# A change to a kernel

A Trainium2 kernel in raw Bass. Each change is traced through the code before it is run; then its result is given, and at the end why.

## The inputs

From the reference program:

~~~python
D_MODEL = 1024
BATCH = 1
SEQ = 512
DEPTH = 1
HEAD_DIM = 128
HEADS_PER_GROUP = 4
DILATION_GROUPS = ((128, 1), (512, 4), (2048, 16))
N_GROUPS = 3
ATT_WIDTH = HEADS_PER_GROUP * HEAD_DIM
QKV_WIDTH = N_GROUPS * ATT_WIDTH
BAND_BLOCK = 128
LRU_WIDTH = D_MODEL
LRU_BLOCKS = 16
LRU_BLOCK_DIM = LRU_WIDTH // LRU_BLOCKS
CONV_WIDTH = 4
LRU_C = 8.0
N_BRANCHES = 2
NORM_EPS = 1e-6
NEG_INF = -1e30
SPLIT_SIZES = (QKV_WIDTH, QKV_WIDTH, QKV_WIDTH, ATT_WIDTH, LRU_WIDTH, LRU_WIDTH, N_BRANCHES * D_MODEL)
IN_WIDTH = 3 * QKV_WIDTH + ATT_WIDTH + 2 * LRU_WIDTH + N_BRANCHES * D_MODEL
DEPTH_2 = 2
GRID_W = 64
CTX_LEN = 256
D_MIX = D_MODEL
N_MIXERS = 4
GROUP_W = D_MIX // N_MIXERS
N_PARTS = 10
D_IN = N_PARTS * GROUP_W
CONV_A_K = 31
DIFF_HEADS = 4
DIFF_DQK = GROUP_W // (2 * DIFF_HEADS)
DIFF_DV = 2 * DIFF_DQK
ROPE_HALF = DIFF_DQK // 2
ROPE_BASE = 10000.0
Q_BLOCK = 128
CHUNK = 128
SG_GROUPS = 4
SG_DIM = GROUP_W // SG_GROUPS
CONV_D_K = 3
D_FF = 4 * D_MODEL
def setup_inputs(seed=0):
    out = dict(first_inputs(seed))
    for name, value in second_inputs(seed + 1).items():
        if name != "x":
            out[name + "_2"] = value
    return out
def setup_inputs(seed=0):
    import zlib
    import numpy as np
    out = dict(_drawn_inputs(seed))
    spreads = {}
    factors = {'b_mod': 3.873,
     'g_pre': 3.011,
     'conv_b': 6.335,
     'b_rg': 60.387,
     'b_ig': 48.782,
     'g_post': 3.747,
     'conv_a_b_2': 8.0,
     'ln_a_g_2': 7.551,
     'ln_a_b_2': 64.0,
     'lam_q1_2': 4.619,
     'lam_k1_2': 6.512,
     'lam_q2_2': 8.0,
     'lam_k2_2': 8.0,
     'subln_g_2': 7.421,
     'sg_ln_g_2': 8.0,
     'sg_ln_b_2': 64.0,
     'sg_b_2': 7.877,
     'norm2_g_2': 4.059}
    for name, (base, spread) in spreads.items():
        noise = np.random.default_rng([zlib.crc32(name.encode()), seed]).standard_normal(out[name].shape)
        drawn = base * np.exp(spread * noise) if base else spread * noise
        out[name] = __import__('jax').numpy.asarray(drawn.astype(out[name].dtype))
    for name, factor in factors.items():
        out[name] = (out[name] * factor).astype(out[name].dtype)
    return out
~~~

## The kernel

This version passes the check below. Parts that the changes do not touch are left out, as marked.

~~~python
import math
from contextlib import ExitStack
import numpy as np
import concourse.bass as bass
from concourse import mybir
F32 = mybir.dt.float32
F32R = mybir.dt.float32r
ACT = mybir.ActivationFunctionType
ALU = mybir.AluOpType
AX_X = mybir.AxisListType.X
P = 128
D = 1024
KT = D // P
T = 512
TC = 256
DH = 128
EPS = 1e-6
TX = T + TC
NEG = -1e30
CW = 256
WF = KT * CW
L2 = 2
GW = 256
TAPS_A = 31
FF = 4096
NFB = FF // D
XPA = TX + 60
XPD = TX + 4
# ... lines 29 to 35 stand in the diff
C_GL = C_U + N_U
C_MRG = C_GL + N_GL
C_PA = C_MRG + N_MRG
C_PB = C_PA + N_PA
C_WO = C_PB + N_PB
QK_AT, V_AT, G_AT = (0, 7, 14, 17), (3, 10), (6, 13)
C_L = C_WO + N_WO
N_WIN, N_WOUT, N_FF = 10, 4, 8 * NFB
N_L = N_WIN + N_WOUT + N_FF
N_CHUNKS = C_L + L2 * N_L
M1, M2 = 3 * KT, 6 * KT
N_MV = M1 + L2 * M2
MV_RING = 3
W_RING = 3
N_FIRST = 3
def w_place(n):
    return n if n < 5 else n % W_RING
def mv_tile(t):
    return t // 2 + (0 if t % 2 else KT) if t < 2 * KT else t
def mv_slots():
    slots, t = {}, 2 * KT
    def take(n, count):
        nonlocal t
        slots[n] = range(t, t + count)
        t += count
    for n in range(N_FIRST, C_U):
        take(n, 3 if n in (14, 15) else 2)
# ... lines 63 to 69 left out
    for b in range(NFB):
        for m_ in range(8):
            take(C_L + N_WIN + N_WOUT + 8 * b + m_, 2 if m_ < 4 else 1)
# ... lines 73 to 120 left out
        self.nc, self.base = nc, ceil32(base)
    def at(self, name, shape, kb, dt=F32):
# ... lines 123 to 129 left out
        self.eng, self.sem, self.n = eng, sem, 0
# ... lines 131 to 139 left out
class Side:
    def __init__(self, sem, name, w, st, bc, sd, rs, nt):
# ... lines 142 to 146 left out
        self.scaled, self.high, self.shifted, self.low = (
            sem(f"{name}_{x}") for x in ("scaled", "high", "shifted", "low"))
def tile(ap, i):
    return ap[:, bass.ds(i, 1), :].rearrange("p o t -> p (o t)")
def build(nc, wst, mst, cbt, vec, xrs, xin, cin, gst, cst, msk, rop, row, sgw, sgb, out):
    with ExitStack() as ctx:
        m = Map(nc, nc.sbuf_base)
        def sem(name):
            return ctx.enter_context(nc.semaphore(name))
# ... lines 156 to 165 left out
        cT = m.at("cT", [P, KT, TC], 76)
# ... lines 167 to 199 left out
        banks = ctx.enter_context(nc.psum_tensor("banks", [P, 8, 512], F32))
        acc = banks[:, 0:4, :].rearrange("p (c b) t -> p c (b t)", c=2)
        aux = banks[:, 4:8, :]
        flat = banks[:].rearrange("p a b -> p (a b)")
        ctx_acc = banks[:, 1, :].rearrange("p (c t) -> p c t", c=2)
# ... lines 205 to 212 left out
        def own_bank(n, c):
            if n in (2, 3):
                return aux[:, 2 * c + n - 2, :]
            return acc[:, c, T * (n % 2):T * (n % 2) + T]
# ... lines 217 to 228 left out
        vb = [m.at(f"vb{b}", [P, 3, 4, 2 * P], kb) for b, kb in enumerate((152, 188))]
# ... lines 230 to 239 left out
        ntc = m.at("ntc", [P, 3, TC], 204.84375)
        nsq1 = m.at("nsq1", [P, KT, TC], 152)
        hch = m.at("hch", [P, KT, TC], 128, F32R)
        hcl = m.at("hcl", [P, KT, TC], 136, F32R)
# ... lines 244 to 246 left out
        nsqc = m.at("nsqc", [P, KT, TC], 160)
        nsqm = m.at("nsqm", [P, KT, TC], 136)
# ... lines 249 to 261 left out
        dconv = m.at("dconv", [P, 2, XPD - 2], 174.8125)
# ... lines 263 to 276 left out
        fch = m.at("fch", [P, KT, TC], 176, F32R)
        fcl = m.at("fcl", [P, KT, TC], 184, F32R)
# ... lines 279 to 291 left out
        acc_ready = [sem(f"acc_ready{c}") for c in range(2)]
        acc_free = [sem(f"acc_free{c}") for c in range(2)]
# ... lines 294 to 299 left out
        x_kept, x_again = sem("x_kept"), sem("x_again")
        stacked = [sem(f"stacked{b}") for b in range(2)]
        x_back = [sem(f"x_back{b}") for b in range(2)]
        SX = Side(sem, "x_norm", T, aux[:, 3, 0:4], aux[:, 1, 0:T], sdx, rsx, ntx)
        SC = Side(sem, "c_norm", TC, aux[:, 0, 0:2], aux[:, 2, 0:TC], sdq, rsq, ntc)
        eps_set, coefs = sem("eps_set"), sem("coefs")
        ctx_part, x_part, ctx_free, x_free = (sem(x) for x in ("ctx_part", "x_part", "ctx_free", "x_free"))
        u_tap0, u_done = sem("u_tap0"), sem("u_done")
        g_loaded = [sem(f"g_loaded{s}") for s in range(2)]
        lru_ps, lru_ri, lru_ta, lru_z, lru_sq, lru_out, lru_hi, lru_lo = (
            sem(f"lru_{x}") for x in ("ps", "ri", "ta", "z", "sq", "out", "hi", "lo"))
        lru_e, lru_sp = sem("lru_e"), sem("lru_sp")
        at_s, at_m, at_nm, at_e, at_p, at_t, at_pt, at_o, at_out = (
            sem(f"at_{x}") for x in ("s", "m", "nm", "e", "p", "t", "pt", "o", "out"))
        ath_done, atl_done = sem("ath_done"), sem("atl_done")
        pa_ready, pa_free = sem("pa_ready"), sem("pa_free")
        mix_done, mxh_done, mxl_done = sem("mix_done"), sem("mxh_done"), sem("mxl_done")
        x_done, post_scaled = sem("x_done"), sem("post_scaled")
        ld_ctx, ld_vec = sem("ld_ctx"), sem("ld_vec")
        ld_sg = sem("ld_sg")
        ld_rope, ld_rows = ([sem(f"ld_{x}{l}") for l in range(L2)] for x in ("rope", "rows"))
        lam_s, lam_e = sem("lam_s"), sem("lam_e")
        glu, cx_zero, conv_step = sem("glu"), sem("cx_zero"), sem("conv_step")
        rot, roped = sem("rot"), sem("roped")
        m_mean, m_cen, m_sq, m_st, m_sd, m_rs, m_bc, m_t, m_fin, gelus = (
            sem(f"ln_{x}") for x in ("mean", "cen", "sq", "st", "sd", "rs", "bc", "t", "fin", "gelu"))
        sv_cen, sv_squared, sv_root = (sem(f"sv_{x}") for x in ("cen", "squared", "root"))
# ... lines 327 to 333 stand in the diff
        sg_added = sem("sg_added")
        f_hi, f_sq, f_lo = (sem(f"ff_{x}") for x in ("hi", "sq", "lo"))
        qk_hi, qk_lo = sem("qk_hi"), sem("qk_lo")
        stored = sem("stored")
        n_pre, n_post = Norm(SX, True), Norm(SX, False)
        n_mix, n_ff, c_mix, c_ff = [], [], [], []
        for l in range(L2):
            n_mix.append(Norm(SX, True))
            n_ff.append(Norm(SX, True))
            c_mix.append(Norm(SC, True))
            if l == 0:
                c_ff.append(Norm(SC, True))
        n_fin = Norm(SX, False)
        block = ctx.enter_context(nc.Block())
        def attend(pe, g):
            def scores(u):
                h, r = u // 4, u % 4
                rows_ = slice(r * P, (r + 1) * P)
                qk = qkb[h % 2]
                if r == 0:
                    for c in range(2):
                        pe.wait_ge(acc_free[c], QK_AT[h] + 3)
                pe.wait_ge(at_m, u)
                pe.matmul(at_sc[:, 0:T], qk[:, 0, rows_], qk[:, 3, :], start=True, stop=True)
                for i in (1, 2):
                    o = T + (i - 1) * P
                    last = pe.matmul(at_sc[:, o:o + P], qk[:, i, rows_], qk[:, 3 + i, rows_], start=True, stop=True)
# ... lines 361 to 417 left out
        def layer(pe, l, gemm, norm_sums, norm_spread, wait_low, weights, step):
            X, XC = [(hxh, hxl, 0, T)], [(hxh, hxl, 0, T), (hch, hcl, T, TC)]
            base = C_L + l * N_L
            own = XC if l == 0 else X
# ... lines 422 to 430 left out
            def by_token(n, s, blocks, place, at):
                wh, wl = (w.rearrange("p (k f) -> p k f", k=KT) for w in (whi[s][:], wlo[n % W_RING][:]))
                for i, b in enumerate(blocks):
# ... lines 434 to 440 left out
            def scores(v):
# ... lines 442 to 457 left out
                else:
                    for e in range(2):
                        for i in range(2):
                            o = TC * (2 * e + i)
                            last = pe.matmul(score[:, o:o + TC], st[:, i, (4 + e) * P:(5 + e) * P], st[:, 2 + i, T:TX],
# ... lines 463 to 526 left out
            def fill(g):
                for v in range(p.units):
                    if g == p.scores(v):
                        scores(v)
                    if g == p.values(v):
                        values(v)
                    if g == p.turned(v):
                        turn(v)
                if g == p.mean:
                    means()
                if g == p.sums:
                    variances()
                if g == p.spread:
                    spread()
                if g == p.mix:
                    s_mixed()
            for j in range(5):
                rhs = XC if j in (3, 4) or l == 0 and j > 1 else X
                if j == 0:
                    gemm(base, 0, rhs, first=(l == 0), ready=lambda k: wait_low(SX, n_mix[l], k),
                         between={(0, 5): lambda: norm_sums(SC, c_mix[1], nsqm)} if l else {})
                elif j == 1 and l:
                    gemm(base + 1, 1, rhs, between={(0, 1): lambda: norm_spread(SC, c_mix[1])})
                elif j == 3:
                    wait_low(SC, c_mix[l], KT - 1)
                    gemm(base + 3, 1, rhs, between={(0, 3): lambda: rotated(0, base + 2)})
                elif j == 4:
                    weights(base + 4)
                    for c in range(2):
                        pe.wait_ge(acc_free[c], base + 4)
                        by_token(base + 4, 0, (3 * c, 3 * c + 1, 3 * c + 2),
                                 lambda b: acc[:, c, CW * (b - 3 * c):CW * (b - 3 * c) + CW],
                                 lambda i: rotated(1, base + 3) if (c, i) == (0, 3) else None).then_inc(acc_ready[c], 1)
                else:
                    gemm(base + j, j % 2, rhs)
            for j in range(5, N_WIN):
                n = base + j
                weights(n)
                if j == 5:
                    per = 3 if l == 0 else 2
                    def at(i):
                        if (c, i) == (0, 2 * per):
                            pe.wait_ge(acc_free[1], n)
                        if i % per == 0:
                            fill(8 * c + i // per)
                    for c in range(2):
                        pe.wait_ge(acc_free[c], n)
                        by_token(n, 1, (2 * c, 2 * c + 1, 4 + c)[:per],
                                 lambda b: acc[:, c, CW * (b % 2):CW * (b % 2) + CW] if b < 4 else ctx_acc[:, b - 4, :],
# ... lines 576 to 588 stand in the diff
            def o_turned(c):
                pe.wait_ge(o_n, 2 * l + c + 1)
                pe.wait_ge(q_on, u0 + p.units)
                for j in range(nj):
                    last = pe.transpose(y_att[c][:, j * P:(j + 1) * P], onat[:, j, c * P:(c + 1) * P], ident)
# ... lines 594 to 600 stand in the diff
            C = XC[1:]
            if l == 0:
                weights(n)
                for c in range(2):
                    pe.wait_ge(acc_free[c], n)
                    for k in range(KT):
                        last = step(n, 1, k, c, C)
                    last.then_inc(ctx_part, 1)
                for c in range(2):
                    for k in range(KT):
                        if (c, k) == (0, 4):
                            norm_sums(SC, c_ff[0], nsqc)
                        if (c, k) == (1, 0):
                            norm_spread(SC, c_ff[0])
                        last = step(n, 1, k, c, X)
                    last.then_inc(acc_ready[c], 1)
                n += 1
                weights(n)
                for k in range(KT):
                    if k == 4:
                        norm_sums(SX, n_ff[0], nsq2)
                    wait_low(SC, c_ff[0], k)
                    for c in range(2):
                        if k == 0:
                            pe.wait_ge(ctx_free, c + 1)
                        step(n, 0, k, c, C)
                norm_spread(SX, n_ff[0])
                for k in range(KT):
                    wait_low(SX, n_ff[0], k)
                    for c in range(2):
                        if k == 0:
                            pe.wait_ge(acc_free[c], n)
                        last = step(n, 0, k, c, X)
                        if k == KT - 1:
                            last.then_inc(acc_ready[c], 1)
            else:
                gemm(n, 1, own)
                norm_sums(SX, n_ff[l], nsq2)
                norm_spread(SX, n_ff[l])
                gemm(n + 1, 0, own, ready=lambda k: wait_low(SX, n_ff[l], k))
            base += N_WOUT
            hid = [(fxh, fxl, 0, T), (fch, fcl, T, TC)] if l == 0 else [(fxh, fxl, 0, T)]
            for b in range(0, NFB):
                for kind in range(2):
                    for i in range(4):
# ... lines 646 to 648 left out
                        if l == 0 and n == base + N_FF - 1:
                            weights(n)
                            for c in range(2):
                                pe.wait_ge(acc_free[c], n)
                                for k in range(KT):
                                    last = step(n, 1, k, c, hid[:1])
                                last.then_inc(x_part, 1)
                            for c in range(2):
                                for k in range(KT):
                                    if (c, k) == (1, 0):
                                        norm_sums(SX, n_mix[1], nsq3, 1)
                                    last = step(n, 1, k, c, hid[1:])
                                last.then_inc(acc_ready[c], 1)
# ... lines 662 to 666 left out
                        gemm(n, i % 2, hid if kind else own, ready=ready)
        def layer_act(act, l, split, norm_square, norm_root, norm_high, mod_shift):
            base = C_L + l * N_L
            two = l == 0
            wx = TX if two else T
# ... lines 672 to 676 left out
            def high(b):
                w = TX if two or b else T
                act.wait_ge(roped, 4 * l + 2 * b + 2)
                act.activation(qk_h[b][:, :, 0:w], qk[b][:, :, 0:w], ACT.Copy).then_inc(qk_hi, 1)
            for j, (dst, func) in enumerate(((av, ACT.Copy), (sigt, ACT.Sigmoid), (qk[0], ACT.Copy),
# ... lines 682 to 684 left out
                wj = TX if two or j in (3, 4) else T
                if j > 2:
                    high(j - 3)
                for c in range(2):
                    act.wait_ge(acc_ready[c], n + 1)
                    if j == 2 and two:
                        act.activation(dst[:, c, 0:T], acc[:, c, 0:T], func)
                        ins = act.activation(dst[:, c, T:TX], acc[:, c, T:TX], func, scale=QSCALE)
                    elif j == 1 and two:
                        act.activation(dst[:, c, 0:T], acc[:, c, 0:T], func)
                        ins = act.activation(dst[:, c, T:TX], acc[:, c, TX:TX + TC], func)
                    else:
                        ins = act.activation(dst[:, c, 0:wj], acc[:, c, 0:wj], func)
# ... lines 698 to 705 left out
            def evict(j, c):
                n = base + j
                if j == 5:
                    act.wait_ge(qk_kept[0], 32 * (l + 1))
                    act.wait_ge(stacked[0], 16 * stacks_in(l, 0))
                    act.wait_ge(acc_ready[c], n + 1)
                    if two and c:
                        act.activation(svn[:, 4:6, :], ctx_acc, ACT.Copy).then_inc(ctx_out, 1)
                    act.activation(svn[:, 2 * c:2 * c + 2, :].rearrange("p b f -> p (b f)"), acc[:, c, 0:T], ACT.Copy
                                   ).then_inc(acc_free[c], 1)
                elif j < 8:
# ... lines 717 to 722 left out
                    act.wait_ge(acc_ready[c], n + 1)
                    if two and c:
                        oc = T + (3 if j == 7 else 0)
                        act.activation(dst[:, :, oc:oc + TC], ctx_acc, ACT.Copy).then_inc(ctx_out, 1)
                    act.activation(dst[:, c, o:o + T], acc[:, c, 0:T], ACT.Copy).then_inc(acc_free[c], 1)
# ... lines 728 to 730 left out
            def upto(g):
                while done[0] + 8 < g and done[0] < 80:
                    done[0] += 8
                    evict(5 + (done[0] - 8) // 16, (done[0] - 8) // 8 % 2)
            def exp(v, part):
                upto(p.scores(v))
# ... lines 737 to 741 left out
                pv, w = prob[:, v % 2, :, :], (TX if v % p.per < 4 else TC)
# ... lines 743 to 745 left out
                else:
                    for e in range(2):
                        o = 2 * e + part
                        ins = act.activation(pv[:, part, TC * e:TC * e + TC], score[:, o * TC:o * TC + TC], ACT.Exp,
# ... lines 750 to 752 left out
            def scaled(v):
                upto(p.values(v))
                h, j, z = v // p.per, v % p.per, 4 * (v % 2)
                act.wait_ge(q_o, u0 + v + 1)
                for e in range(1 if j < 4 else 2):
                    ins = act.activation(onat[:, j + e, 64 * h:64 * h + 64], vals[:, 64 * e:64 * e + 64], ACT.Identity,
                                         scale=drs[:, z + 2 * e:z + 2 * e + 1])
                ins.then_inc(q_on, 1)
            def out(v):
                upto(p.turned(v))
                w = TX if v % p.per < 4 else 2 * TC
# ... lines 764 to 767 left out
            def square_o(c):
                act.wait_ge(q_on, u0 + p.units * (c + 1) // 2)
                act.activation(osq[:, 0:nj, :], onat[:, 0:nj, c * P:(c + 1) * P], ACT.Square).then_inc(o_sq, 1)
# ... lines 771 to 775 left out
            def run(v0, v1):
                for part in range(2):
                    exp(v0, part)
                for v in range(v0, v1):
                    if v + 1 < v1:
                        exp(v + 1, 0)
                    if v > v0:
                        scaled(v - 1)
# ... lines 784 to 788 left out
            scaled(p.cut - 1)
            act.wait_ge(acc_free[1], base + 7)
            for j in range(nj):
                ins = act.activation(svn[:, j, :], svn[:, j, :], ACT.Gelu_apprx_tanh, accum_out=sv_sum[:, j:j + 1])
            ins.then_inc(gelus, 1)
            act.activation(ug[:, :, 0:wx], ug[:, :, 0:wx], ACT.Gelu_apprx_tanh).then_inc(gelus, 1)
            upto(p.mean)
            act.wait_ge(m_cen, l + 1)
            act.activation(sqm[:, :, 0:wx], yca[:, :, 0:wx], ACT.Square).then_inc(m_sq, 1)
            act.wait_ge(sv_cen, l + 1)
            for j in range(nj):
                ins = act.activation(svq[:, j, :], svn[:, j, :], ACT.Square, accum_out=sv_sq[:, j:j + 1])
            ins.then_inc(sv_squared, 1)
            square_o(0)
            act.wait_ge(sv_squared, l + 1)
            act.activation(sv_sd[:, 0:nj], sv_sq[:, 0:nj], ACT.Sqrt, bias=epsc, scale=1.0 / GW).then_inc(sv_root, 1)
            upto(p.sums)
            act.wait_ge(m_st, l + 1)
            act.activation(lnd[:, 0:nj], ps_st[:, 0:nj], ACT.Sqrt, bias=epsc, scale=1.0 / GW).then_inc(m_sd, 1)
            root_o(0)
            upto(p.spread)
            def affine(c, src, func, g, b):
                act.activation(src[:, c, 0:wx], src[:, c, 0:wx], func, bias=vcol(b, c, 1), scale=vcol(g, c, 1)
                               ).then_inc(m_fin, 1)
            for c in range(2):
                act.wait_ge(m_t, 2 * l + c + 1)
                affine(c, yca, ACT.Silu, f"lag{l}", f"lab{l}")
            upto(p.mix)
            run(p.cut, p.units)
            upto(89)
# ... lines 819 to 824 stand in the diff
                elif k in (6, 7):
                    act.wait_ge(acc_free[1], base + N_WIN)
                    x, xc = dconv[:, c, 0:T], dconv[:, c, T + 2:T + 2 + TC]
                elif k in (0, 1):
                    act.wait_ge(m_fin, 2 * l + 2)
                    x, xc = yca[:, c, 0:T], yca[:, c, T:TX]
                else:
                    act.wait_ge(o_t, 2 * l + c + 1)
                    x, xc = y_att[c][:, 0:T], y_att[c][:, T:TX]
                ins = act.activation(hxh[:, k, :], x, ACT.Copy)
# ... lines 835 to 849 stand in the diff
                scaled(last)
# ... lines 851 to 859 stand in the diff
                for c in range(2):
                    act.wait_ge(acc_free[c], n + 1)
                    norm_square(SX, xT, nsq2, 2 * j + c)
                    if two:
                        norm_square(SC, cT, nsqc, 2 * j + c)
                split(n + 2)
            n = base + N_WOUT - 1
            act.wait_ge(coefs, 2 * l + 2)
            if two:
                for c in range(2):
                    act.wait_ge(ctx_free, c + 1)
                    norm_square(SC, cT, nsqc, KT - 2 + c)
                norm_root(SC, c_ff[0])
                act.wait_ge(acc_free[0], n + 1)
                norm_square(SX, xT, nsq2, KT - 2)
                for k in range(KT):
                    if k == 5:
                        act.wait_ge(acc_free[1], n + 1)
                        norm_square(SX, xT, nsq2, KT - 1)
                    norm_high(SC, c_ff[0], hch, k, mod_shift(1, k, 1))
            else:
                for c in range(2):
                    act.wait_ge(acc_free[c], n + 1)
                    norm_square(SX, xT, nsq2, KT - 2 + c)
            norm_root(SX, n_ff[l])
            for k in range(KT):
                norm_high(SX, n_ff[l], hxh, k, mod_shift(1, k, 0))
            split(n + 2)
            base += N_WOUT
            def ff(b, end=False):
                for i in range(2):
                    for s in range(2):
                        n = 8 * b + (base + 2 * i + s)
                        for c in range(2):
                            t = 4 * i + 2 * s + c
                            f0 = KT * b + (KT * NFB * l + t)
                            act.wait_ge(acc_ready[c], n + 1)
                            act.wait_ge(f_sq, f0 + 1)
                            act.activation(relu[:, c, 0:wx], acc[:, c, 0:wx], ACT.Relu).then_inc(acc_free[c], 1)
                            act.wait_ge(acc_free[c], n + 1)
                            ins = act.activation(fxh[:, t, :], relu[:, c, 0:T], ACT.Square)
                            if two:
# ... lines 902 to 904 left out
                for i in range(4):
                    if end and i < 3:
                        for c in range(2):
                            act.wait_ge(acc_free[c], 8 * b + base + 4 + i + 1)
                            norm_square(SX, xT, (nsq3, nsqf)[l], 2 * i + c)
                            if two:
# ... lines 911 to 936 left out
        def layer_dve(dve, link, l, split, norm_inverse, norm_scale, modulate, modulation, coefficients):
            base = C_L + l * N_L
            two = l == 0
            wx = TX if two else T
# ... lines 941 to 949 left out
            wc = XPA - 30 if two else T
            p = PLAN[l]
            u0 = p.u0
            for o, w in ((0, 15), (T + 15, 30), (TX + 45, 15))[:3 if two else 2]:
# ... lines 954 to 966 left out
            def low(b):
                w = TX if two or b else T
# ... lines 969 to 985 left out
            for j in range(5):
                n = base + j
                if j == 1:
# ... lines 989 to 992 left out
                    for c in range(2):
                        dve.wait_ge(acc_free[c], n + 1)
                        for o, d, w in ((0, 15, T), (T, T + 45, TC))[:2 if two else 1]:
# ... lines 996 to 1001 left out
                if j == 2:
                    conv(13 if two else 11)
                if j > 2:
                    rotate(j - 3)
                    if j == 4:
                        split(n + 1)
                    low(j - 3)
                    conv((7, 9)[j - 3] if two else 11)
                if j != 3:
                    split(n + 2)
            def cx_pads():
                dve.wait_ge(stacked[0], 16 * stacks_in(l, 0))
                for b in range(2):
                    dve.wait_ge(qk_kept[b], 32 * (l + 1))
                for o, w in ((0, 1), (T + 1, 2), (TX + 3, 1))[:3 if two else 2]:
                    ins = dve.memset(cx[:, :, o:o + w], 0.0)
                ins.then_inc(cx_zero, 1)
            def evict(j, c):
                n = base + j
                if j == 5 and c:
                    cx_pads()
                if j == 8:
                    dve.wait_ge(acc_free[1], n)
                    dve.wait_ge(acc_ready[c], n + 1)
                    if two and c:
                        dve.tensor_tensor(cx[:, :, T + 3:T + 3 + TC], ctx_acc, cx[:, :, T + 3:T + 3 + TC], ALU.mult
                                          ).then_inc(ctx_out, 1)
                    dve.tensor_tensor(cx[:, c, 1:1 + T], acc[:, c, 0:T], cx[:, c, 1:1 + T], ALU.mult
                                      ).then_inc(acc_free[c], 1)
                if j == 9:
                    dve.wait_ge(d_taps, 2 * l + 2)
                    dve.wait_ge(acc_ready[c], n + 1)
                    ins = dve.tensor_tensor(dconv[:, c, 0:T], acc[:, c, 0:T], dconv[:, c, 0:T], ALU.mult)
                    if two and c:
                        ins = dve.tensor_tensor(dconv[:, :, T + 2:T + 2 + TC], ctx_acc, dconv[:, :, T + 2:T + 2 + TC],
                                                ALU.mult)
                    ins.then_inc(acc_free[c], 1)
                if c and j < 8:
                    due[0] = n + 2
            due = [None]
            def weights_due():
                if due[0] is not None:
                    split(due[0])
                due[0] = None
            def short_conv():
                wd = XPD - 2 if two else T
                dve.wait_ge(acc_free[1], base + 9)
                for tap in range(3):
                    for c in range(2):
                        w = vcol(f"cdw{l}", 3 * c + tap, 1)
                        if tap == 0:
                            ins = dve.tensor_scalar(dconv[:, c, 0:wd], cx[:, c, 0:wd], w, None, ALU.mult)
                        else:
                            dve.wait_ge(d_step, 4 * l + 2 * (tap - 1) + c + 1)
                            ins = dve.scalar_tensor_tensor(dconv[:, c, 0:wd], cx[:, c, tap:tap + wd], w,
                                                           dconv[:, c, 0:wd], ALU.mult, ALU.add)
                        ins.then_inc(d_step if tap < 2 else d_taps, 1)
            done = [0]
            def upto(g):
                while done[0] + 8 < g and done[0] < 80:
                    done[0] += 8
                    evict(5 + (done[0] - 8) // 16, (done[0] - 8) // 8 % 2)
            def maxima(v):
                upto(p.scores(v))
                z = 4 * (v % 2)
                dve.wait_ge(q_s, u0 + v + 1)
                if v % p.per < 4:
                    dve.tensor_reduce(dnm[:, z:z + 2], score.rearrange("p (i k) -> p i k", i=2), AX_X, ALU.max,
                                      negate=True).then_inc(q_m, 1)
                else:
                    dve.tensor_reduce(dnm[:, z:z + 4], score[:, 0:4 * TC].rearrange("p (i k) -> p i k", i=4), AX_X,
                                      ALU.max, negate=True).then_inc(q_m, 1)
            def combine(v):
# ... lines 1075 to 1082 left out
                for e in range(2 if ctx_ else 1):
                    o, w = (TC * e, TC) if ctx_ else (0, TX)
# ... lines 1085 to 1105 left out
            def run(v0, v1, more=0, late=()):
                maxima(v0)
                for v in range(v0, v1):
                    if v + 1 < v1:
                        maxima(v + 1)
                    weights_due()
# ... lines 1112 to 1120 left out
            upto(p.mean)
            dve.wait_ge(m_mean, l + 1)
            for c in range(2):
                for o, so, w in ((0, 0, T), (T, T + 30, TC))[:2 if two else 1]:
# ... lines 1125 to 1131 left out
            dve.tensor_tensor(svn[:, 0:nj, :], svn[:, 0:nj, :], by_row(sv_mean), ALU.subtract).then_inc(sv_cen, 1)
            weights_due()
            sub_sums(0)
            dve.wait_ge(sv_root, l + 1)
            link(dve.reciprocal(sv_rs[:, 0:nj], sv_sd[:, 0:nj]))
            dve.tensor_tensor(snat[:, 0:nj, :], svn[:, 0:nj, :], by_row(sv_rs), ALU.mult).then_inc(s_nat, 1)
            upto(p.sums)
            weights_due()
            dve.wait_ge(m_sd, l + 1)
            dve.reciprocal(lnr[:, 0:nj], lnd[:, 0:nj]).then_inc(m_rs, 1)
            upto(p.spread)
            dve.wait_ge(m_bc, l + 1)
            for c in range(2):
                dve.tensor_tensor(yca[:, c, 0:wx], yca[:, c, 0:wx], score[:, 0:wx], ALU.mult).then_inc(m_t, 1)
            upto(p.mix)
            weights_due()
            dve.wait_ge(gelus, 2 * l + 2)
            for i, (c, ps) in enumerate(((1, score), (0, turned))):
                dve.wait_ge(s_mix, 2 * l + i + 1)
                if i:
                    dve.wait_ge(s_out, 2 * l + 1)
                dve.wait_ge(sg_bias, 2 * l + 2)
                dve.scalar_tensor_tensor(tmp[:, 0:wx].rearrange("p (j q) -> p j q", q=P),
                                         ps[:, 0:wx].rearrange("p (j q) -> p j q", q=P), vcol(f"sgg{l}", c, 1),
                                         bsg[:, c:c + 1, :].to_broadcast([P, nj, P]), ALU.mult, ALU.add
                                         ).then_inc(sg_added, 1)
                dve.wait_ge(sg_added, 2 * l + i + 1)
# ... lines 1159 to 1166 stand in the diff
                src = {4: ug, 6: dconv, 0: yca}.get(k - c)
                x = src[:, c, 0:T] if src is not None else y_att[c][:, 0:T]
                o = T + 2 if src is dconv else T
                xc = src[:, c, o:o + TC] if src is not None else y_att[c][:, T:TX]
                dve.wait_ge(y_hi, KT * l + i + 1)
                ins = dve.tensor_tensor(hxl[:, k, :], x, hxh[:, k, :].bitcast(F32), ALU.subtract)
# ... lines 1173 to 1186 stand in the diff
                    g0 = mod2_0 + 2 * (3 * KT * part + 2 * KT) + z
                    x_ = tile(dst, t)
                    ins = dve.scalar_tensor_tensor(x_, acc[:, c, o:o + w], small[:, bass.ds(2 * t + g0, 1)], x_,
                                                   ALU.mult, ALU.add)
                ins.then_inc(done, 1)
            both = (0, 1) if two else (0,)
            base += N_WIN
            dve.wait_ge(x_back[0], 16 * (l + 1))
            dve.wait_ge(x_back[1], 32 + 16 * l)
            for j in range(N_WOUT - 1):
                n = base + j
                for c in range(2):
                    dve.wait_ge(acc_ready[c], n + 1)
                    residual(2 * j + c, c, 0, both, acc_free[c])
                split(n + 2)
            n = base + N_WOUT - 1
            def last_x(c):
                dve.wait_ge(acc_ready[c], n + 1)
                residual(KT - 2 + c, c, 0, (0,), acc_free[c])
            if two:
                for c in range(2):
                    dve.wait_ge(ctx_part, c + 1)
                    residual(KT - 2 + c, c, 0, (1,), ctx_free)
                norm_inverse(SC, c_ff[0])
                last_x(0)
                modulate(SC, c_ff[0], cT, hch, hcl, 1, 1, late={5: lambda: last_x(1)})
# ... lines 1213 to 1222 left out
            def ff(b, end=False):
                for i in range(2):
                    for s in range(2):
                        n = 8 * b + (base + 2 * i + s)
                        for c in range(2):
# ... lines 1228 to 1235 left out
                            if two:
# ... lines 1237 to 1241 left out
                for i in range(4):
                    n = 8 * b + (base + 4 + i)
                    if end and two and i == 3:
# ... lines 1245 to 1248 left out
                        for c in range(2):
                            dve.wait_ge(acc_ready[c], n + 1)
# ... lines 1251 to 1258 left out
                    for c in range(2):
                        dve.wait_ge(acc_ready[c], n + 1)
                        residual(2 * i + c, c, 1, both, acc_free[c])
                    if not (end and (not two and i > 1)):
                        split(n + 2)
                    ff_modulation(b, 4 + i)
                    if end and two and i == 2:
# ... lines 1266 to 1270 left out
        def _(sync):
# ... lines 1272 to 1275 left out
            def load_w(n):
                sync.wait_ge(acc_ready[1], n - W_RING + 1)
# ... lines 1278 to 1294 left out
            sync.wait_ge(acc_ready[1], N_FIRST)
# ... lines 1296 to 1307 left out
            def keep_qk(l, b):
                w = TX if l == 0 or b else T
                if b == 0:
                    sync.wait_ge(x_kept, 16 * (l + 1))
                    sync.wait_ge(SX.low, KT * (n_mix[l].m + 1))
                    sync.wait_ge(SC.scaled, KT * (c_mix[l].m + 1))
                for part, src in enumerate((qk_h[b], qk_l[b])):
# ... lines 1315 to 1322 left out
            def load_stack(l, h):
# ... lines 1324 to 1330 left out
                for b, parts in enumerate(STACKED):
                    w = TX if l == 0 or b else T
                    for i, part in enumerate(parts):
# ... lines 1334 to 1343 left out
            for n in range(N_CHUNKS):
                if n == C_L + N_WIN + N_WOUT:
# ... lines 1346 to 1348 left out
                if n == C_PB:
                    sync.wait_ge(acc_ready[1], C_PB)
# ... lines 1351 to 1371 left out
        def _(pool):
# ... lines 1373 to 1388 left out
            pool.wait_ge(acc_ready[1], C_PB)
# ... lines 1390 to 1416 left out
        def _(pe):
            def gemm(n, s, rhs, first=False, ready=None, between={}, order=tuple(range(KT)), at=None, fill=None):
                weights(n)
                steps = [(k, c) for k in order for c in range(2)] if ready else \
                    [(k, c) for c in range(2) for k in order]
                for k, c in steps:
                    if (c, k) in between:
                        between[c, k]()
                    if fill:
                        fill(n, KT * c + k)
                    if k == order[0] and not first:
# ... lines 1428 to 1430 left out
                    last = step(n, s, k, c, rhs, order, at and (lambda r: at(n, c)))
                    if k == order[-1]:
                        last.then_inc(acc_ready[c], 1)
# ... lines 1434 to 1454 left out
            def step(n, s, k, c, rhs, order=(0, KT - 1), at=None):
                wh = whi[s][:].rearrange("p (k c f) -> p k c f", k=KT, f=P)
                wl = wlo[w_place(n)][:].rearrange("p (k c f) -> p k c f", k=KT, f=P)
                for w, part in ((wh, 0), (wh, 1), (wl, 0)):
                    for r in rhs:
                        o = at(r) if at else acc[:, c, r[2]:r[2] + r[3]]
                        last = pe.matmul(o, w[:, k, c, :], r[part][:, k, :],
                                         start=(k == order[0] and w is wh and part == 0),
                                         stop=(k == order[-1] and w is wl))
                return last
            HX = [(hxh, hxl, 0, T)]
            def fill(n, i):
                attend(pe, 16 * (n - FILLED) + i)
            def gemm_by_token(n, s):
                weights(n)
                wh, wl = (w.rearrange("p (k f) -> p k f", k=KT) for w in (whi[s], wlo[w_place(n)]))
                for c in range(2):
                    if n > N_FIRST:
                        pe.wait_ge(acc_free[c], n - 3 if n < 6 else n - 1)
                    for i in range(2):
                        o = own_bank(n, c)[:, CW * i:CW * i + CW]
                        b = slice(P * (2 * c + i), P * (2 * c + i) + P)
                        for k in range(KT):
                            if k % 2 == 0:
                                fill(n, KT * c + 4 * i + k // 2)
# ... lines 1480 to 1482 left out
                    last.then_inc(acc_ready[c], 1)
# ... lines 1484 to 1486 left out
            for k in range(KT):
                pe.wait_ge(first_lo, k + 1)
                wait_low(SX, n_pre, k)
                for n in range(N_FIRST):
                    for c in range(2):
                        last = step(n, n, k, c, HX, at=lambda r: own_bank(n, c))
                        if k == KT - 1:
                            last.then_inc(acc_ready[c], 1)
            for n in range(N_FIRST, C_MRG):
# ... lines 1496 to 1498 left out
                else:
                    gemm(n, s, HX, at=own_bank, fill=fill)
# ... lines 1501 to 1510 left out
            for j in range(N_PA):
# ... lines 1512 to 1515 left out
                for c in range(4):
# ... lines 1517 to 1527 left out
                    last.then_inc(pa_ready if c < 2 else acc_ready[c % 2], 1)
# ... lines 1529 to 1534 left out
            gemm(C_WO + 2, 0, HX, between={(0, 4): lambda: norm_sums(SC, c_mix[0], nsq1),
# ... lines 1536 to 1540 left out
            for c in range(2):
                pe.wait_ge(acc_free[c], C_L)
                for k in range(KT):
                    wait_low(SC, c_mix[0], k)
                    step(C_L, 0, k, c, [(*hc, T, TC)])
# ... lines 1546 to 1548 left out
            for c in range(2):
                for k in range(KT):
                    step(C_L + 1, 1, k, c, [(*hc, T + TC, TC)])
            norm_sums(SX, n_mix[0], nsq2)
            norm_spread(SX, n_mix[0])
            for l in range(L2):
                layer(pe, l, gemm, norm_sums, norm_spread, wait_low, weights, step)
# ... lines 1556 to 1558 left out
        def _(act):
# ... lines 1560 to 1562 left out
            def split(n):
# ... lines 1564 to 1567 left out
                if n > N_FIRST:
                    act.wait_ge(acc_ready[1], n - 1 if n > 5 else n - 3)
# ... lines 1570 to 1575 left out
            def norm_high(d, q, hi, k, shift):
                act.wait_ge(d.scaled, KT * q.m + k + 1)
# ... lines 1578 to 1614 left out
            def evict(n, c):
                act.wait_ge(acc_ready[c], n + 1)
# ... lines 1617 to 1625 left out
            def u_out(n, c):
                t = 2 * (n - C_U) + c
                act.wait_ge(acc_ready[c], n + 1)
# ... lines 1629 to 1654 left out
            for n in range(C_GL, C_MRG):
                for c in range(2):
                    act.wait_ge(acc_ready[c], n + 1)
# ... lines 1658 to 1661 left out
            def merged(j):
                for c in range(2):
                    act.wait_ge(acc_ready[c], C_MRG + j + 1)
                    act.activation(tile(gates, 2 * j + c), own_bank(C_MRG + j, c), ACT.Sigmoid).then_inc(acc_free[c], 1)
                split(C_MRG + j + 2)
            for j in range(N_MRG):
# ... lines 1668 to 1670 left out
                for g, (dst, b) in enumerate(((r_, "b_rg"), (i_, "b_ig"))):
# ... lines 1672 to 1689 left out
            for j in range(N_WO):
                n = C_WO + j
                for c in range(2):
                    act.wait_ge(acc_ready[c], n + 1)
                    act.activation(in_order(nsq[:, 2 * j + c, :]), by_residue(acc[:, c, 0:T]), ACT.Square
# ... lines 1695 to 1719 left out
        def _(dve):
# ... lines 1721 to 1747 left out
            def norm_scale(d, q, src, k, scale):
# ... lines 1749 to 1752 left out
                dve.scalar_tensor_tensor(d.nt[:, k % 3, :], src[:, k, :], scale, d.bc, ALU.mult, ALU.mult
                                         ).then_inc(d.scaled, 1)
# ... lines 1755 to 1769 left out
            def coefficients(l):
                link(dve.tensor_tensor(mod2, mvc[:], vcol(f"ada_b{l}"), ALU.add))
                for i, g in enumerate(("n1g", "n2g")):
# ... lines 1773 to 1833 left out
            for n in range(N_FIRST, C_GL):
# ... lines 1835 to 1841 left out
                for i in range(16):
                    attend_dve(dve, link, 16 * (n - FILLED) + i)
                    for k, t in enumerate(MV_SLOTS.get(n, ())):
# ... lines 1845 to 1876 left out
            for j in range(N_PA):
                for c in range(4):
                    t = 4 * j + c
                    dve.wait_ge(pa_ready if c < 2 else acc_ready[c % 2], 2 * j + c + 1 if c < 2 else C_PA + j + 1)
# ... lines 1881 to 1887 left out
            for j in range(N_PB):
                n = C_PB + j
                for c in range(2):
                    t = 2 * j + c
                    dve.wait_ge(acc_ready[c], n + 1)
# ... lines 1893 to 1902 left out
            for j in range(N_WO):
                n = C_WO + j
                for c in range(2):
                    dve.wait_ge(SX.squared, KT * n_post.i + 2 * j + c + 1)
                    dve.tensor_copy(in_order(o32[:, 2 * j + c, :]), by_residue(acc[:, c, 0:T])).then_inc(acc_free[c], 1)
# ... lines 1908 to 1944 left out
def layout(inp):
# ... lines 1946 to 1997 left out
    c = np.reshape(inp["ctx_2"][0].T, (KT, P, TC)).transpose(1, 0, 2)
# ... lines 1999 to 2045 left out
~~~

## The check

Each version is built for the chip and then run in the instruction-level simulator with its race detector on. The run must end, and the outputs must be finite and agree with the reference within bounds. A version can fail by a data race, a semaphore race, a deadlock, NaN or inf, wrong values, a read of memory that it has not written, or a refusal by the build. The simulator fills memory that was never written with NaN and refuses most reads of bytes that still belong to an earlier tile.

## Change 1, to the kernel above

~~~diff
--- before.py
+++ after.py
@@ -29,7 +29,7 @@
 CONV_STEPS = 2 * TAPS_A
 QSCALE = 32 ** -0.5
 W_IN_ORDER = (0, 1, 2, 3, 4, 6, 5, 8, 9, 7)
-Y_ORDER = (4, 5, 6, 7, 0, 1, 2, 3)
+Y_ORDER = (4, 5, 0, 1, 6, 7, 2, 3)
 N_ATT, N_U, N_GL, N_MRG, N_PA, N_PB, N_WO = 20, 4, 4, 8, 2, 4, 4
 C_ATT = 0
 C_U = C_ATT + N_ATT
@@ -327,7 +327,7 @@
         s_nat, s_mix, s_out, sg_bias = (sem(x) for x in ("sg_nat", "sg_mix", "sg_out", "sg_bias"))
         pads, d_step, d_taps = sem("pads"), sem("d_step"), sem("d_taps")
         y_hi, y_lo = sem("y_hi"), sem("y_lo")
-        ctx_out = sem("ctx_out")
+        ctx_out, hx_free = sem("ctx_out"), sem("hx_free")
         q_s, q_m, q_e, q_w, q_t, q_pt, q_o, q_on = (
             sem(f"diff_{x}") for x in ("s", "m", "e", "w", "t", "pt", "o", "on"))
         o_sq, o_var, o_sd, o_n, o_t = (sem(f"sub_{x}") for x in ("sq", "var", "sd", "n", "t"))
@@ -576,13 +576,17 @@
                                  at).then_inc(acc_ready[c], 1)
                     continue
                 for c in range(2):
-                    for k in range(KT):
-                        fill(16 * (j - 5) + 8 * c + k)
-                        if k == 0:
+                    tail = j == N_WIN - 1 and c == 1
+                    order = Y_ORDER if tail else tuple(range(KT))
+                    for i, k in enumerate(order):
+                        fill(16 * (j - 5) + 8 * c + i)
+                        if i == 0:
                             pe.wait_ge(acc_free[c], n)
-                        if k == 0 and c == 0 and l == 0:
+                        if i == 0 and c == 0 and l == 0:
                             pe.wait_ge(ctx_out, j - 5)
-                        last = step(n, j % 2, k, c, own, at=lambda r: ctx_acc[:, c, :] if r[2] else acc[:, c, 0:T])
+                        last = step(n, j % 2, k, c, own, order, lambda r: ctx_acc[:, c, :] if r[2] else acc[:, c, 0:T])
+                        if tail and i < 4:
+                            last.then_inc(hx_free, 1)
                     last.then_inc(acc_ready[c], 1)
             for g in range(80, 90):
                 fill(g)
@@ -594,7 +598,7 @@
                 last.then_inc(o_t, 1)
             base += N_WIN
             gemm(base, 0, own, ready=lambda k: pe.wait_ge(y_lo, KT * l + Y_ORDER.index(k) + 1),
-                 between={(0, 0): lambda: o_turned(0), (0, 2): lambda: o_turned(1)}, order=Y_ORDER)
+                 between={(0, 7): lambda: o_turned(0), (0, 2): lambda: o_turned(1)}, order=Y_ORDER)
             for j in range(1, N_WOUT - 1):
                 gemm(base + j, j % 2, own)
             n = base + N_WOUT - 1
@@ -819,6 +823,10 @@
             def y_high(i):
                 k = Y_ORDER[i]
                 c = k % 2
+                if i < 4:
+                    act.wait_ge(hx_free, 4 * l + i + 1)
+                else:
+                    act.wait_ge(acc_ready[1], base + N_WIN)
                 if k in (4, 5):
                     act.wait_ge(s_out, 2 * l + 2)
                     x, xc = ug[:, c, 0:T], ug[:, c, T:TX]
@@ -835,15 +843,14 @@
                 if two:
                     ins = act.activation(hch[:, k, :], xc, ACT.Copy)
                 ins.then_inc(y_hi, 1)
-            act.wait_ge(acc_ready[1], base + N_WIN)
             last = p.units - 1
-            if not two:
-                scaled(last)
-                square_o(1)
             y_high(0)
             y_high(1)
             if two:
                 out(last)
+            else:
+                scaled(last)
+                square_o(1)
             y_high(2)
             y_high(3)
             if two:
@@ -851,9 +858,10 @@
                 square_o(1)
             y_high(4)
             root_o(1)
-            for i in range(5, KT):
-                y_high(i)
+            y_high(5)
             split(base + N_WIN + 1)
+            y_high(6)
+            y_high(7)
             base += N_WIN
             for j in range(N_WOUT - 1):
                 n = base + j
@@ -1159,8 +1167,7 @@
                 dve.tensor_tensor(ug[:, c, 0:wx], tmp[:, 0:wx], ug[:, c, 0:wx], ALU.mult).then_inc(s_out, 1)
             run(p.cut, p.units, late={p.cut: short_conv, p.cut + 1: lambda: split(base + N_WIN),
                                          p.cut + 2: lambda: sub_norm(0)})
-            upto(89)
-            weights_due()
+            upto(80)
             def y_low(i):
                 k = Y_ORDER[i]
                 c = k % 2
@@ -1173,14 +1180,18 @@
                 if two:
                     ins = dve.tensor_tensor(hcl[:, k, :], xc, hch[:, k, :].bitcast(F32), ALU.subtract)
                 ins.then_inc(y_lo, 1)
-            for i in range(4):
-                y_low(i)
+            y_low(0)
+            y_low(1)
+            upto(89)
+            y_low(2)
+            y_low(3)
             sub_sums(1)
             y_low(4)
             sub_norm(1)
-            for i in range(5, KT):
-                y_low(i)
+            y_low(5)
             split(base + N_WIN + 1)
+            y_low(6)
+            y_low(7)
             def residual(t, c, part, segs, done):
                 for z in segs:
                     dst, o, w = ((xT, 0, T), (cT, T, TC))[z]
~~~

### Trace

1. The diff, hunk by hunk.
 - `Y_ORDER` becomes (4,5,0,1,6,7,2,3).
 - A semaphore `hx_free` is added.
 - The loop for j=6..9 runs the last half (j=9, c=1) in `Y_ORDER` and increments `hx_free` after its first four k.
 - `o_turned(0)` moves from (0,0) to (0,7) in the first output gemm.
 - `y_high` waits on `hx_free` for i<4, otherwise on `acc_ready[1]`; the blanket wait on `acc_ready[1]` goes.
 - ACT: for layer 1, `scaled(last)` and `square_o(1)` move behind `y_high(1)`; `split(base + N_WIN + 1)` moves before `y_high(6)`.
 - DVE: `upto(89)` becomes `upto(80)`, `weights_due()` goes, `upto(89)` sits behind `y_low(1)`, and the split moves before `y_low(6)`.

2. The tail half. Does the new order break accumulation? `step` takes `start=(k == order[0] and w is wh and part == 0)` and stop at `order[-1]`. With order (4,...,3), k=4 starts and k=3 stops, both passed through. The increments: i=0..3 carry `hx_free`, and i=7 carries `acc_ready[1]`, so no instruction gets two. Layer 0 ends at 4 and layer 1 at 8, and `4 * l + i + 1` gives 1..4 then 5..8. Only PE increments it. Closed.

3. Does `y_high(0)` overwrite k=4 while PE still reads it? Half c=0 has gone through all k before half c=1. Within c=1, i=0 is k=4, and its increment sits on the last matmul of that step. The Trainium skill states that matmuls start and complete in program order, so the hi, lo and context reads of k=4 are over at `hx_free`=1. The same holds for k=5,0,1. For k=6,7,2,3 the wait is `acc_ready[1]` >= base+10. DVE writes `hxl` after `y_hi`, hence after the same event. Closed.

4. Source data of `y_high`. i=0,1 (k=4,5) wait `s_out` 2l+2; i=2,3 (k=0,1) wait `m_fin` 2l+2; i=4,5 (k=6,7) wait `acc_free[1]` base+10; i=6,7 (k=2,3) wait `o_t` 2l+1 and 2l+2. The DVE map `{4: ug, 6: dconv, 0: yca}.get(k - c)` gives the same sources. Closed.

5. Deadlock over `o_turned`. The gemm with `ready` visits k=4,5,0,1,6,7,2,3. Before k=7 it needs `y_lo` 5, from `y_low(4)`, which needs `y_high(4)`, which needs DVE's eviction of j=9, c=1, placed behind `y_low(1)`. `y_low(1)` needs `hx_free` 2 only. `o_turned(0)` runs before the wait for k=7 and feeds `y_high(6)`. `o_turned(1)` runs before k=2 and needs `o_n` 2l+2 from `sub_norm(1)`, which lies before `y_low(5)`; `root_o(1)` on ACT lies before `y_high(5)`. The split of base+11 waits `acc_ready[1]` >= base+10 on ACT, already reached. No cycle among the printed lines.

6. The DVE eviction count. `while done[0] + 8 < g and done[0] < 80`: `upto(80)` runs until done=72, so nine evictions, the last being index 8, j=9, c=0. `upto(89)` then takes index 9, j=9, c=1. Is a pending split lost with `weights_due()`? `due` is set only for `c and j < 8`, at index 5 at the latest. `short_conv` at p.cut waits `acc_free[1]` >= base+9, which DVE itself supplies at index 7, so index 5 lies earlier, and `run` calls `weights_due()` on every trip. Nothing is pending. Closed.

7. What else did the old place of `upto(89)` order? In layer 0 the last eviction also reads the context: `dve.tensor_tensor(dconv[:, :, T + 2:T + 2 + TC], ctx_acc, ...)`, and the increment after it is `acc_free[1]`. `ctx_acc = banks[:, 1, :]`, that is bank 1, both 256-column halves. The eviction of j=9, c=0 reads only `acc[:, 0, 0:T]`, bank 0, and raises `acc_free[0]` to base+10.

8. Who writes bank 1 next? `gemm(base, 0, own, ready=...)` with `own = XC` in layer 0. Its step passes no `at`, so the place is `acc[:, c, r[2]:r[2] + r[3]]`. `acc` joins banks (0,1) for c=0, so `acc[:, 0, 512:768]` is bank 1, columns 0..255: the bytes of `ctx_acc[:, 0, :]`. The first step is (k=4, c=0), the second (k=4, c=1).

9. What holds the first step back? The condition `if k == order[0] and not first` leads into left-out lines; the loop handles one c at a time, and elsewhere the idiom is `pe.wait_ge(acc_free[c], n)`. For c=0 that means `acc_free[0]` >= base+10, met by the bank-0 eviction. `ready(4)` asks `y_lo` >= 1. Formerly `y_low(0)` followed `upto(89)`, so `y_lo`=1 implied that the `ctx_acc` read was behind it. Now `y_low(0)` and `y_low(1)` come first, so `y_lo`=1 says nothing about that read.

10. Is there another path? `ctx_out` is raised for j=5..8 only, and PE waits on it only up to j=9 (value 4). The wait on `acc_free[1]` belongs to step (4, c=1), after the bank-1 write. `fill(80..89)` can hang on ACT's `out(last)`, placed behind `y_high(1)`, which needs `hx_free` and `s_out`, not the eviction. `weights(base)` needs the split of base+10, issued inside DVE's earlier `run`. `o_turned(0)`, which waited on `q_on`, has left (0,0), and `q_on` comes from ACT in any case. So the DVE read of bank 1 and the PE write with start into the same columns are unordered. The Trainium skill, on PSUM, says two engines on one bank and quadrant are not arbitrated and raise a collision.

11. Layer 1: `own` is X only, so c=0 writes bank 0, freed by `acc_free[0]`, and c=1 waits `acc_free[1]`. Clean there.

12. Weighing. The `hx_free` handoff and the DVE/ACT ordering hold. The fault is in layer 0: PE's first output matmul into bank 1 against DVE's pending read of `ctx_acc`, once ordered through `y_lo`. The left-out gemm wait could cover it only by asking for `acc_free[1]` at c=0. The forecast is a data race on PSUM bank 1.

Verdict before the run: it fails with a data race (chance of passing: 19 in 100).

### Result

The version failed with a data race.

~~~text
PsumBankConflict: PSUM bank conflict (core 0): PE WRITE(banks) and the earlier DVE READ(banks) both use PSUM bank 1, partitions 0-31, and nothing orders them: the earlier instruction is DVE instruction #707 and engine PE is only synchronized with DVE instructions through #703.
Prior Instruction I-16042 : DVE TensorTensor out=[dt.float32@dconv_116_set+514:[[1540, 128], [770, 2], [1, 256]]] in=[dt.float32@banks_set+512:[[4096, 128], [1, 512]], dt.float32@dconv_116_set+514:[[1540, 128], [770, 2], [1, 256]]] op=AluOpType.mult  update:S[acc_free1]++1
Current Instruction I-5754 :  PE Matmult out=[dt.float32@banks_set+512:[[4096, 128], [1, 256]]] in=[dt.float32r@hch_93_set+1024:[[2048, 128], [1, 256]], dt.float32r@whi_f_51_set+1024:[[6144, 128], [1, 128]]] start_tensor_calc=True stop_tensor_calc=False tile_size=(128, 128) tile_position=(0, 0) 
~~~

## Trying a fix

Steps 7 to 10 found this. DVE instruction #707 is the layer-0 read of `ctx_acc` at `banks_set+512`, raising `acc_free1`; the PE write there takes `hch_93_set+1024`, k=4, and PE knows DVE only through #703. Before that gemm, PE must wait for `acc_free[1]` in layer 0.

~~~diff
--- before.py
+++ after.py
@@ -598,4 +598,6 @@
                 last.then_inc(o_t, 1)
             base += N_WIN
+            if l == 0:
+                pe.wait_ge(acc_free[1], base)
             gemm(base, 0, own, ready=lambda k: pe.wait_ge(y_lo, KT * l + Y_ORDER.index(k) + 1),
                  between={(0, 7): lambda: o_turned(0), (0, 2): lambda: o_turned(1)}, order=Y_ORDER)
~~~

After `base += N_WIN`, the count `base` is reached by the j=9, c=1 eviction, whose increment follows the `ctx_acc` read. That eviction needs `y_low(1)`, `hx_free` 2 and `acc_ready[1]`, all supplied by PE work before the gemm, so no cycle is visible. Later `acc_free[1]` increments follow this gemm. Layer 1 has no context write in this gemm and is unchanged. The remaining risk is a second conflict in left-out lines, such as around `y_att` or the moved splits. Chance of passing: 87 in 100.

The patched version passed the check.

The run confirms that the wait closes the conflict in the simulator; no chip ran the patched version. It cures the fault. It also holds that gemm's first bank-0 matmul, which does not need this wait. The forecast's "all supplied by PE work before the gemm" is false: `y_low(1)` is DVE work, resting on ACT's `y_high(1)` and DVE's `s_out`. The absence of a cycle stands.

## Why change 1 failed

The Trainium skill's PSUM page gives the rule: engines on one bank and quadrant must be ordered by semaphore. Before the change, `y_low(0)` came after `upto(89)`, so the wait on `y_lo` covered the context read too. The page adds that colliding readers mostly get wrong data; by inference, an early matmul could also overwrite context sums not yet read.

The trace in hindsight. The forecast was right. Steps 7 to 9 decided it and hold. Recounted: nine evictions by `upto(80)`, `hx_free` 1 to 4 and 5 to 8, `ctx_out` up to 4; all agree. One clause is too strong: step 5 says that `y_low(1)` needs `hx_free` 2 only, but `y_high(1)` also waits on `s_out`, as step 4 states; DVE raises that earlier, so the conclusion of step 5 stands. Steps 9 and 10 rested on the left-out wait in `gemm`, assumed to ask `acc_free[c]`; the failing run settles that it does not cover the read at c=0. Step 5 took `sub_norm(1)` as the source of `o_n` from unprinted lines, and the `fill(80..89)` remark in step 10 was a guess.

To carry over. When a queue's block of work is moved behind an instruction whose semaphore another engine waits on, list every PSUM access in the moved block and check that a wait before another engine's next access to the same bank and quadrant still covers it, including context segments that sit in another half's accumulator range.
